# A change to a kernel

A Trainium2 kernel in raw Bass. Each change is traced through the code before it is run; then its result is given, and at the end why.

## The inputs

From the reference program:

~~~python
D_MODEL = 1024
BATCH = 1
SEQ = 256
DEPTH = 1
MEM_LEN = 256
HEAD_DIM = 128
ATTN_HEADS = 6
ATTN_KV_HEADS = 2
ATTN_GROUP = ATTN_HEADS // ATTN_KV_HEADS
WINDOW = 128
BLOCK = 128
ROPE_DIM = HEAD_DIM // 4
ROPE_THETA = 500000.0
LRU_WIDTH = 768
LRU_BLOCKS = 6
LRU_BLOCK_W = LRU_WIDTH // LRU_BLOCKS
CONV_WIDTH = 4
CONV_LEFT = CONV_WIDTH // 2
LRU_C = 8.0
MEM_HEADS = 4
N_BRANCH = 3
PEER_HEADS = 8
PEER_KEYS = 128
PEER_EXPERTS = PEER_KEYS * PEER_KEYS
PEER_QDIM = 256
PEER_HALF = PEER_QDIM // 2
PEER_TOPK = 16
PEER_CHUNK = 128
EPS = 1e-6
NEG_INF = -1e30
ATTN_Q_W = ATTN_HEADS * HEAD_DIM
ATTN_KV_W = ATTN_KV_HEADS * HEAD_DIM
MEM_Q_W = MEM_HEADS * HEAD_DIM
GATE_W = N_BRANCH * D_MODEL
IN_W = ATTN_Q_W + 2 * ATTN_KV_W + 2 * LRU_WIDTH + MEM_Q_W + GATE_W
DEPTH_2 = 2
MIX_WIDTH = 512
N_BRANCH_2 = 4
RET_HEADS = 4
RET_DK = MIX_WIDTH // RET_HEADS
RET_DV = MIX_WIDTH // RET_HEADS
RET_CHUNK = 128
ROPE_BASE = 10000.0
CONV_CH = MIX_WIDTH
CONV_WIDTH_2 = 31
SWA_HEADS = 8
def setup_inputs(seed=0):
    out = dict(first_inputs(seed))
    for name, value in second_inputs(seed + 1).items():
        if name != "x":
            out[name + "_2"] = value
    return out
def setup_inputs(seed=0):
    import zlib
    import numpy as np
    out = dict(_drawn_inputs(seed))
    spreads = {}
    factors = {'attn_sink': 8.0, 'lru_br': 2.734, 'swa_sinks_2': 2.986, 'g_mem': 2.724, 'lru_bi': 2.96}
    for name, (base, spread) in spreads.items():
        noise = np.random.default_rng([zlib.crc32(name.encode()), seed]).standard_normal(out[name].shape)
        drawn = base * np.exp(spread * noise) if base else spread * noise
        out[name] = __import__('jax').numpy.asarray(drawn.astype(out[name].dtype))
    for name, factor in factors.items():
        out[name] = (out[name] * factor).astype(out[name].dtype)
    return out
~~~

## The kernel

This version passes the check below. Parts that the changes do not touch are left out, as marked.

~~~python
import numpy as np
import concourse.bass as bass
from concourse import mybir
ALU = mybir.AluOpType
ACT = mybir.ActivationFunctionType
AXIS_X = mybir.AxisListType.X
F32 = mybir.dt.float32
F32R = mybir.dt.float32r
U32 = mybir.dt.uint32
I32 = mybir.dt.int32
P = 128
TOKENS, D = 256, 1024
TILES = TOKENS // P
# ... lines 14 to 17 left out
Q_HEADS, KV_HEADS, MEM_HEADS = 6, 2, 4
# ... lines 19 to 31 left out
SWA_HEADS, SWA_DIM, SWA_WINDOW = 8, 64, 128
# ... lines 33 to 38 left out
KEEP_WARM = 8
# ... lines 40 to 121 left out
STREAM_BANKS, SIDE = 3, 3
RAW_SLOTS, SPLIT_SLOTS = 3, 4
AHEAD = SPLIT_SLOTS - 1
# ... lines 125 to 143 left out
        self.hi, self.lo = hi, lo
# ... lines 145 to 148 left out
        self.k, self.unit, self.stages = k, 0, set()
# ... lines 150 to 153 left out
        for _ in main:
# ... lines 155 to 175 left out
        self.e, self.sem, self.count = engine, k.sem(name), 0
    def then(self, instruction):
        self.count += 1
        instruction.then_inc(self.sem, 1)
        self.e.wait_ge(self.sem, self.count)
class Kernel:
    def __init__(self, nc, dram, out):
# ... lines 183 to 186 left out
        self.bank = [nc.alloc_psum_tensor(f"stream_bank{i}", [P, 512], F32) for i in range(STREAM_BANKS)]
        self.bank += [nc.alloc_psum_tensor(f"side_bank{i}", [P, 512], F32) for i in range(5)]
        self.free = [self.sem(f"bank_free{i}") for i in range(8)]
        self.uses, self.over, self.bank_of = [0] * 8, {}, {}
# ... lines 191 to 194 left out
    def sem(self, name):
        if name not in self.sems:
            self.sems[name] = self.nc.alloc_semaphore(name)
        return self.sems[name]
    def lo_count(self):
        U = self.place_of
# ... lines 201 to 227 left out
    def pair(self, name, shape, at=None):
        size = 4 * int(np.prod(shape[1:]))
        hi = self.place(name + "_hi", shape, F32R, at)
# ... lines 231 to 236 left out
    def small(self, name, n):
        if name not in self.small_at:
            a = self.smalls_used
            self.smalls_used += n
            assert self.smalls_used <= self.smalls.shape[1], name
            self.small_at[name] = a
        a = self.small_at[name]
        return self.smalls[:, a:a + n]
# ... lines 245 to 247 left out
        self.ident, self.iota, self.inv_freq = base[:, 0:P], base[:, P:2 * P], base[:, 2 * P:2 * P + 1]
        self.ones = self.place("ones", [P, P])
# ... lines 250 to 252 left out
        self.diag = self.place("diag_rms", [P, TILES, P])
# ... lines 254 to 266 left out
        self.memT = self.pair("memT", [P, KD, TOKENS], at=self.top - 2 * 16 * 4 * TOKENS)
# ... lines 268 to 275 left out
        at = self.addr(self.gates)
        self.x_in = self.place("x_in", [P, TILES, D], at=at)
        self.m_in = self.place("m_in", [P, TILES, D], at=at + 8192)
        self.squares = self.place("squares", [P, TILES, D], at=at + 16384)
        self.km = self.place("km", [P, MEM_HEADS, TOKENS])
        self.vm = self.place("vm", [P, TILES, MIX])
# ... lines 282 to 287 left out
        self.lru_t = self.place("t1", [P, 2, TOKENS])
        self.rope_c, self.rope_s = self.place("rope_c", [P, TOKENS]), self.place("rope_s", [P, TOKENS])
        self.pos_i = self.place("pos_i", [P, TOKENS], I32, at=self.addr(self.lru_b))
# ... lines 291 to 309 left out
        at = [ex + TOPK_AT]
# ... lines 311 to 334 left out
        at, c = 0, {}
# ... lines 336 to 370 left out
        at = self.addr(self.gates2)
# ... lines 372 to 375 left out
STATS = {n: i + 1 for i, n in enumerate(("nm", "nx", "nf", "nl", "n1.0", "n2.0", "n1.1", "n2.1"))}
TURNS = {n: 4 * i for i, n in enumerate(("nm", "nx", "nf", "n1.0", "n2.0", "n1.1", "n2.1"))}
# ... lines 378 to 380 left out
class Head:
    def __init__(self, k, kind, h, layer=0):
        self.kind, self.h = kind, h
        if kind == "swa":
# ... lines 385 to 387 left out
            rows = slice(half * SWA_DIM, (half + 1) * SWA_DIM)
# ... lines 389 to 428 left out
def pe_program(k):
    nc, pe = k.nc, k.nc.tensor
    mm, U, at = nc.tensor.matmul, k.place_of, Rounds(k)
    unit_mm, tm_mm = k.sem("unit_mm"), k.sem("tm_mm")
    rotation, turn, tm_count = [0, 1, 2], [0], [0]
    k.mm_done = {}
    def take(b, label):
        if k.uses[b]:
            pe.wait_ge(k.free[b], k.uses[b])
        k.uses[b] += 1
        k.over[label] = (k.free[b], k.uses[b])
        k.bank_of[label] = b
        return k.bank[b]
    def mm3(out, l, r, start, stop):
        mm(out, l.hi, r.hi, start=start, stop=False)
        mm(out, l.hi, r.lo, start=False, stop=False)
        return mm(out, l.lo, r.hi, start=False, stop=stop)
    def unit(n):
# ... lines 447 to 449 left out
    def fm_unit(key, i, rhs, chunks, outs=1, ready=None):
        n = U[key, i]
        w = unit(n)
        bank = take(rotation[turn[0] % len(rotation)], (key, i))
# ... lines 454 to 461 left out
        last.then_inc(unit_mm, 1)
        at.unit = n + 1
    def tm_unit(key, i, lhs, first, chunks, width, banks, start, stop, ready=None):
        n = U[key, i]
        w = unit(n)
        wd = min(width, 512)
        ends = [(t, h) for t in range(TILES) for h in range(len(banks[t]))]
        for c in range(chunks):
            if ready is not None:
                pe.wait_ge(*ready(first + c))
            for t, h in ends:
# ... lines 473 to 475 left out
                if stop and c == chunks - 1:
                    if (t, h) == ends[-1]:
                        k.mm_done[key, i, t, h] = (unit_mm, n + 1)
                    else:
                        last.then_inc(tm_mm, 1)
                        tm_count[0] += 1
                        k.mm_done[key, i, t, h] = (tm_mm, tm_count[0])
        last.then_inc(unit_mm, 1)
# ... lines 484 to 502 stand in the diff
        return lambda c: k.over[name, c // 2]
    def token_major(key, units, chunks, width, lhs, ready=None):
        banks = [[take(SIDE + t, (key, t))] for t in range(TILES)]
        for u in range(units):
            tm_unit(key, u, lhs, u * chunks, chunks, width, banks, u == 0, u == units - 1, ready)
            yield
    def head(s, ready):
        bank = take(SIDE + s.place % 2, ("score", s.number))
        for sem, count in ready:
            pe.wait_ge(sem, count)
        for (t, k0, kn), (a, _) in zip(s.segments, s.where):
            last = mm(bank[:, a:a + kn], s.q(t), s.k(k0, kn), start=True, stop=True)
# ... lines 515 to 519 left out
        bank = take(SIDE + 2, ("turn", s.number))
        pe.wait_ge(k.sem("normed"), s.number + 1)
        for (t, k0, kn), (a, _) in zip(s.segments, s.where):
            for j in range(kn // P):
                c = (k0 // P + j) * TOKENS + t * P
                last = nc.tensor.transpose(bank[:, c:c + P], s.S[:, a + j * P:a + (j + 1) * P], k.ident)
        last.then_inc(k.sem("turned"), 1)
        yield
        bank = take(SIDE + 3, ("head", s.number))
# ... lines 529 to 531 left out
        for i, kt in enumerate(order):
            a, n = min(s.blocks[kt]) * P, len(s.blocks[kt]) * P
            last = mm(bank[:, a:a + n], s.v(kt), s.PT[:, kt * TOKENS + a:kt * TOKENS + a + n],
# ... lines 535 to 537 left out
    def project_out(key, lhs, ready):
        for half in range(2):
            banks = [[take(SIDE + 2 * half + t, (key, half, t))] for t in range(TILES)]
            for u in range(4):
                tm_unit(key, half * 4 + u, lhs, 2 * u, 2, 512, banks, u == 0, u == 3, ready if half == 0 else None)
    def mixer():
# ... lines 544 to 553 stand in the diff
        def lru_gates(i):
            for kind in range(2):
                bank = take(SIDE + 4, ("lru", i, kind))
                pe.wait_ge(k.sem("lru_conv"), LRU_BLOCKS)
                if i == 0:
                    pe.wait_ge(k.sem("landed_lru_w"), 16)
                for d in range(2):
                    last = mm(bank[:, d * TOKENS:(d + 1) * TOKENS], k.lru_w[:, (kind * 2 + d) * 6 + i, :], k.xc[:, i, :],
# ... lines 562 to 586 left out
        def rope():
            for c in ROPE_ORDER:
                while not at.reached("qk", c):
                    yield
                bank = take(SIDE + 2 + ROPE_ORDER.index(c) % 2, ("rope", c))
# ... lines 592 to 594 left out
                mm(bank[:, 0:TOKENS], k.swap1, k.qk[:, c, :], start=True, stop=True).then_inc(k.sem("rope_mm"), 1)
                yield
            yield
        def attention():
            while not at.reached("qm", MEM_HEADS - 1) or "rope_tables" not in at.stages:
                yield
            yield from pipeline([head(Head(k, "mem", h), [k.over["qm", h], k.over["km", h], k.over["vm", 1]])
                                 for h in range(MEM_HEADS)])
            at.stages.add("p_mem")
            yield from rope()
# ... lines 605 to 613 stand in the diff
                yield
            yield from token_major("va", 2, 4, 256, k.hT, chunks_of("nx"))
            for key, n in MIXER_FM:
                for i in range(n):
# ... lines 618 to 624 left out
            for key, n, first, chunks in SPANS:
# ... lines 626 to 629 left out
                else:
                    pe.wait_ge(*k.over["head", MEM_HEADS - 1 if key == "p_mem" else HEADS_MIXER - 1])
# ... lines 632 to 638 left out
    def peer():
        keep_warm("nf")
        for _ in norm_turns(k.X, "nf"):
            pass
        for i in range(2 * PEER_HEADS):
            fm_unit("peer_q", i, k.h2T, KD, ready=chunks_of("nf") if i == 0 else None)
        def scores(t):
            for b4 in range(4):
                bank = take(SIDE + b4, ("scores", t, b4))
                for j in range(4):
                    i = 4 * b4 + j
                    last = mm(bank[:, j * P:(j + 1) * P], k.queries[:, i, t * P:(t + 1) * P], k.sub_keys[:, i, :],
                              start=True, stop=True)
                last.then_inc(k.sem("scores_mm"), 1)
        def turn_slots(t):
            bank = take(SIDE + 4, ("slots", t))
            pe.wait_ge(k.sem("slots_picked"), t + 1)
            for j in range(3):
                last = nc.tensor.transpose(bank[:, j * P:(j + 1) * P],
                                           k.picked[:, j, :, :].rearrange("p a b -> p (a b)"), k.ident)
            last.then_inc(k.sem("slots_turned"), 1)
        def spread_gates(g):
            bank = take(SIDE + g % 2, ("gates", g))
# ... lines 662 to 690 left out
    def layer(l):
        name = lambda s: f"{s}.{l}"
        keep_warm(name("n1"))
        for _ in norm_turns(k.X, name("n1")):
# ... lines 695 to 758 left out
        def retention():
            for c in range(8):
# ... lines 761 to 768 left out
                mm(bank[:, 0:TOKENS], k.swap2, k.rqk[:, c, :], start=True, stop=True).then_inc(k.sem("rot_mm"), 1)
# ... lines 770 to 774 left out
        def retention_head(h):
# ... lines 776 to 789 left out
            mm(bank[:, P:2 * P], scores[:, 2 * P:3 * P], v(1), start=False, stop=True).then_inc(k.sem("ret_y"), 1)
# ... lines 791 to 803 left out
        def swa_square_sum(i):
# ... lines 805 to 807 left out
            mm(bank[:, 0:TOKENS], k.half_ones, k.swa_t[:, i % 2, :], start=True, stop=True).then_inc(k.sem("swa_sum"), 1)
# ... lines 809 to 879 left out
        for _ in norm_turns(k.X, name("n2")):
# ... lines 881 to 894 left out
def act_program(k):
    nc, act = k.nc, k.nc.scalar
    activation, U, at = nc.scalar.activation, k.place_of, Rounds(k)
    unit_mm, own = k.sem("unit_mm"), Own(k, act, "act_own")
    def hi(n):
        if n >= len(k.plan):
            return
        w = k.width(n)
        act.wait_ge(k.sem(f"landed_raw{n % RAW_SLOTS}"), 16 * (n // RAW_SLOTS + 1))
        if n >= SPLIT_SLOTS:
            act.wait_ge(unit_mm, n - SPLIT_SLOTS + 1)
        activation(k.unit_hi[n % SPLIT_SLOTS][:, 0:w], k.raw[n % RAW_SLOTS][:, 0:w], ACT.Copy).then_inc(k.sem("unit_hi"), 1)
    def advance(key, i):
        n = U[key, i]
        hi(n + AHEAD)
        at.unit = n + 1
        return n
    def evict(key, i, dst, func=ACT.Copy, **kw):
        n = advance(key, i)
        b = k.bank_of[key, i]
        act.wait_ge(unit_mm, n + 1)
        activation(dst, k.bank[b][:, 0:TOKENS], func, **kw).then_inc(k.free[b], 1)
    def evict_token_major(key, dst, width, func=ACT.Copy):
        for t in range(TILES):
            act.wait_ge(unit_mm, at.unit)
            activation(dst[:, t, :], k.bank[SIDE + t][:, 0:width], func).then_inc(k.free[SIDE + t], 1)
    def norm_squares(name, x, ready, junk):
        sq = k.small(name + "_sq", 2 * TILES)
        if ready[0][0] == (0, 0):
            act.wait_ge(k.sem("ones_set"), 1)
            activation(k.small(name + "_t", 1), k.ones[:, 0:1], ACT.Sqrt)
        for (t, h), (sem, count) in ready:
# ... lines 927 to 930 left out
    def norm_stats(name, x, ready, junk):
        norm_squares(name, x, ready, junk).then_inc(k.sem("norm_squares"), 1)
        r = k.small(name + "_r", TILES)
        act.wait_ge(k.sem("norm_sums"), STATS[name])
        activation(r, r, ACT.Sqrt, scale=1.0 / D).then_inc(k.sem("norm_roots"), 1)
    def norm_hi(name, gcol, out):
        for k2 in range(KD // 2):
            act.wait_ge(k.sem("norm_turned"), TURNS[name] + k2 + 1)
            for j in range(2):
                c = 2 * k2 + j
                last = activation(out.hi[:, c, :], k.bank[SIDE + k2][:, j * TOKENS:(j + 1) * TOKENS], ACT.Identity,
                                  scale=k.col(gcol, c))
            last.then_inc(k.sem("norm_hi"), 1)
            yield
    def split_hi(dst, src, sem, scale=1.0):
        activation(dst, src, ACT.Copy, scale=scale).then_inc(k.sem(sem), 1)
    def head(s):
# ... lines 948 to 951 left out
        src, scale = (k.bank[b], s.scale) if s.bias is None else (s.S, 1.0)
        for i, (a, kn) in enumerate(s.where):
            last = activation(s.S[:, a:a + kn], src[:, a:a + kn], ACT.Exp, bias=s.mx[:, i:i + 1], scale=scale,
                              accum_out=s.den[:, i:i + 1])
        if s.bias is None:
            last.then_inc(k.free[b], 1)
# ... lines 958 to 961 left out
        for i, (a, kn) in enumerate(s.where):
            last = activation(s.S[:, a:a + kn], s.S[:, a:a + kn], ACT.Identity, scale=s.den[:, i:i + 1])
# ... lines 964 to 971 left out
        last.then_inc(k.free[SIDE + 2], 1)
        yield
        act.wait_ge(k.sem("pv"), s.number + 1)
        split_hi(s.out.hi, k.bank[SIDE + 3][s.rows, 0:TOKENS], "head_hi")
# ... lines 976 to 994 stand in the diff
            yield
            yield
            yield
            act.wait_ge(k.sem("angles"), 1)
# ... lines 999 to 1003 left out
            activation(ya, ya, ACT.Exp, scale=-1.0).then_inc(k.sem("lam_exp"), 1)
            for _ in range(5):
                yield
            at.stages.add("smalls")
        def lru_gates(i):
            j, bank = i % LRU_BATCH, k.bank[SIDE + 4]
            for kind in range(2):
# ... lines 1011 to 1017 left out
                for d in range(2):
                    last = activation(dst[:, j, d, :], bank[:, d * TOKENS:(d + 1) * TOKENS], ACT.Tanh, scale=0.5,
                                      bias=hb[:, kind * 12 + d * 6 + i:kind * 12 + d * 6 + i + 1])
                last.then_inc(k.free[SIDE + 4], 1)
                if kind == 0:
                    act.wait_ge(*k.over["lru", i, 0])
                    for func, to in ((ACT.Tanh, b_), (ACT.Exp, a_)):
                        for d in range(2):
                            c = c8[:, d * 6 + i:d * 6 + i + 1]
                            activation(to[:, j, d, :], a_[:, j, d, :], func, scale=c, bias=c)
                yield
            yield
        def lru():
# ... lines 1031 to 1035 left out
            for half in range(LRU_BLOCKS // LRU_BATCH):
# ... lines 1037 to 1040 left out
                activation(b_[:, :, :, :], b_[:, :, :, :], ACT.Sqrt, scale=-0.5).then_inc(k.sem("lru_roots"), 1)
# ... lines 1042 to 1044 left out
                for i in blocks:
                    yield
                    act.wait_ge(k.sem("lru_gated"), i + 1)
                    split_hi(k.branch.hi[:, 6 + i, :], k.lru_t[:, 0, :], "lru_hi")
# ... lines 1049 to 1056 left out
        def attention():
            while not at.reached("qm", MEM_HEADS - 1) or "rope_tables" not in at.stages:
                yield
            act.wait_ge(unit_mm, U["vm", 3] + 1)
            yield from pipeline([head(Head(k, "mem", h)) for h in range(MEM_HEADS)])
            at.stages.add("p_mem")
            yield from rope()
            yield from pipeline([head(Head(k, "attn", h)) for h in range(Q_HEADS)])
# ... lines 1065 to 1076 stand in the diff
                advance("va", u)
                yield
            evict_token_major("va", k.v_a, 256)
            for i in range(LRU_BLOCKS):
                evict("xl", i, k.xl[:, i, CONV_LEFT:CONV_LEFT + TOKENS])
                yield
            for i in range(MEM_HEADS):
                evict("qm", i, k.qm[:, i, :])
                yield
            for i in range(8):
                evict("qk", i, k.qk[:, i, :])
                yield
            for i in range(LRU_BLOCKS):
                evict("gl", i, k.gl[:, i, :], ACT.Gelu_apprx_tanh)
# ... lines 1091 to 1094 left out
            for i in range(24):
                evict("gate", i, k.gates[:, i, :], ACT.Tanh, scale=0.5, bias=hgb[:, i:i + 1])
                yield
            for key, n, first, chunks in SPANS:
                while key not in at.stages:
                    yield
                for i in range(KD // (2 if chunks == 4 else 1)):
                    advance(key, i)
                    if key == "p_lru":
                        act.wait_ge(*k.over[key, i])
                        split_hi(k.hT.hi[:, i, :], k.gates[:, 2 * KD + i, :], "merged_hi", 0.5)
# ... lines 1106 to 1109 left out
    def peer():
# ... lines 1111 to 1115 left out
        for _ in norm_hi("nf", "g_ffn", k.h2T):
            pass
        for i in range(2 * PEER_HEADS):
            evict("peer_q", i, k.queries[:, i, :])
        def score_rows(t):
            for b4 in range(4):
                act.wait_ge(k.sem("scores_mm"), 4 * t + b4 + 1)
                activation(k.scores[t][:, 4 * b4:4 * b4 + 4, :],
                           k.bank[SIDE + b4][:, :].rearrange("p (a k) -> p a k", a=4), ACT.Copy).then_inc(k.free[SIDE + b4], 1)
# ... lines 1125 to 1128 left out
        def slot_columns(t):
# ... lines 1130 to 1133 left out
            activation(k.gate_hi[:, cols], k.slot_T[:, 2, cols], ACT.Copy).then_inc(k.free[SIDE + 4], 1)
        def first_keys(g, half):
# ... lines 1136 to 1145 left out
            activation(hot[:, 0:tokens, :], away[:, 0:tokens, :], ACT.Relu, scale=-1.0, bias=1.0).then_inc(
                k.sem("first_hot"), 1)
        def evict_gated(r):
            b, m = k.bank_of["peer_u", r], tokens_gated(r)
            act.wait_ge(unit_mm, U["peer_u", r] + 1)
# ... lines 1151 to 1157 left out
            last.then_inc(k.free[b], 1)
        def expert_hi(j):
            if j == 0:
                act.wait_ge(unit_mm, U["peer_u", KEYS - 1] + 1)
# ... lines 1162 to 1164 left out
            if j >= 3:
                act.wait_ge(unit_mm, U["peer_v", j - 3] + 1)
# ... lines 1167 to 1190 left out
    def layer(l):
# ... lines 1192 to 1198 left out
        for _ in norm_hi(name("n1"), name("norm1"), k.hT2):
# ... lines 1200 to 1205 left out
        def convolution():
# ... lines 1207 to 1222 left out
            activation(var, var, ACT.Sqrt).then_inc(k.sem("conv_roots"), 1)
# ... lines 1224 to 1231 left out
        def gating_norm():
            while not at.reached(name("gv"), 3):
                yield
            for t in range(TILES):
# ... lines 1236 to 1238 left out
                activation(ag[:, 1:2], ag[:, 1:2], ACT.Sqrt).then_inc(k.sem("gelu_v_root"), 1)
# ... lines 1240 to 1262 left out
        def retention_head(h):
# ... lines 1264 to 1269 left out
            activation(var, var, ACT.Sqrt).then_inc(k.sem("ret_root"), 1)
# ... lines 1271 to 1287 left out
        def swa():
# ... lines 1289 to 1294 left out
            activation(k.swa_var[:, :, :], k.swa_var[:, :, :], ACT.Sqrt).then_inc(k.sem("swa_roots"), 1)
# ... lines 1296 to 1372 left out
        for _ in norm_hi(name("n2"), name("norm2"), k.hT2):
            pass
        for i in range(KF):
            n = advance(name("gt"), i)
            act.wait_ge(unit_mm, n + 1)
            if i >= 2:
                act.wait_ge(k.sem("hidden_lo"), KF * l + i - 1)
            activation(k.t1[:, i % 2, :], k.bank[k.bank_of[name("gt"), i]][:, 0:TOKENS], ACT.Tanh, scale=0.5).then_inc(
# ... lines 1381 to 1383 left out
            split_hi(k.hidden.hi[:, i, :], k.t2[:, i % 2, :], "hidden_hi", 0.5)
# ... lines 1385 to 1390 left out
def dve_program(k):
    nc, dve, V = k.nc, k.nc.vector, k.nc.vector
    U, at, own = k.place_of, Rounds(k), Own(k, dve, "dve_own")
    unit_mm, unit_hi, unit_lo = k.sem("unit_mm"), k.sem("unit_hi"), k.sem("unit_lo_dve")
# ... lines 1395 to 1402 left out
    def advance(key, i):
        n = U[key, i]
        lo(n + AHEAD)
        at.unit = n + 1
        return n
    def norm_sums(name):
        sq, r = k.small(name + "_sq", 2 * TILES), k.small(name + "_r", TILES)
        dve.wait_ge(k.sem("norm_squares"), STATS[name])
        V.scalar_tensor_tensor(r, sq[:, 0:TILES], EPS * D, sq[:, TILES:], ALU.add, ALU.add).then_inc(k.sem("norm_sums"), 1)
        dve.wait_ge(k.sem("norm_roots"), STATS[name])
        own.then(V.reciprocal(r, r))
# ... lines 1414 to 1420 stand in the diff
        last.then_inc(k.sem("norm_diag"), 1)
    def norm_lo(name, gcol, out):
        for k2 in range(KD // 2):
            dve.wait_ge(k.sem("norm_hi"), TURNS[name] + k2 + 1)
            for j in range(2):
                c = 2 * k2 + j
                last = V.scalar_tensor_tensor(out.lo[:, c, :], k.bank[SIDE + k2][:, j * TOKENS:(j + 1) * TOKENS],
                                              k.col(gcol, c), out.hi[:, c, :], ALU.mult, ALU.subtract)
            last.then_inc(k.free[SIDE + k2], 1)
            yield
    def half_lo(dst, src, hi, hi_done, lo_done):
        dve.wait_ge(*hi_done)
        V.scalar_tensor_tensor(dst, src, 0.5, hi, ALU.mult, ALU.subtract).then_inc(k.sem(lo_done), 1)
    def head(s):
        yield
        bank, label, n = k.bank[SIDE + s.place % 2], ("score", s.number), len(s.where)
# ... lines 1437 to 1440 left out
        if s.bias is not None:
            src = s.S
            for i, (a, kn) in enumerate(s.where):
                last = V.scalar_tensor_tensor(s.S[:, a:a + kn], bank[:, a:a + kn], s.scale, s.bias(i), ALU.mult, ALU.add)
            last.then_inc(k.free[SIDE + s.place % 2], 1)
# ... lines 1446 to 1451 left out
        else:
            last = V.tensor_scalar(s.mx, s.mx, -s.scale, None, ALU.mult)
# ... lines 1454 to 1456 left out
        if s.sink is not None:
            dve.wait_ge(k.sem("exped"), s.number - MEM_HEADS + 1)
# ... lines 1459 to 1465 left out
        V.tensor_tensor(s.out.lo, k.bank[SIDE + 3][s.rows, 0:TOKENS], s.out.hi, ALU.subtract).then_inc(k.free[SIDE + 3], 1)
        yield
    def add_out(key, res):
        for half in range(2):
            for u in range(4 - half):
                advance(key, half * 4 + u)
            for t in range(TILES):
                cols = slice(half * 512, (half + 1) * 512)
                dve.wait_ge(*k.mm_done[key, half * 4 + 3, t, 0])
                V.tensor_tensor(k.X[:, t, cols], k.bank[SIDE + 2 * half + t][:, :], res[:, t, cols], ALU.add).then_inc(
                    k.free[SIDE + 2 * half + t], 1)
    def add_wide(key, last_unit):
        for t in range(TILES):
            for h in range(2):
                cols = slice(h * 512, (h + 1) * 512)
                dve.wait_ge(*k.mm_done[key, last_unit, t, h])
                V.tensor_tensor(k.X[:, t, cols], k.bank[SIDE + 2 * t + h][:, :], k.X[:, t, cols], ALU.add).then_inc(
                    k.free[SIDE + 2 * t + h], 1)
# ... lines 1484 to 1487 left out
    def gated_sum(gate, bank, label, outs):
        dve.wait_ge(unit_mm, U[label] + 1)
        b = k.bank_of[label]
        V.scalar_tensor_tensor(gate, gate, 1.0, bank[:, 0:outs * TOKENS].rearrange("p (a t) -> p a t", a=outs),
                               ALU.add, ALU.mult).then_inc(k.free[b], 1)
        dve.wait_ge(*k.over[label])
# ... lines 1494 to 1506 stand in the diff
        hgb, hb, c8, ya = k.small("hgb", 24), k.small("hb", 24), k.small("c8", 12), k.small("ya", 12)
# ... lines 1508 to 1513 stand in the diff
            at.stages.add("inputs_read")
        def tables():
            two_pi = 2 * np.pi
            c1 = 6.28125
# ... lines 1518 to 1522 left out
            dve.wait_ge(k.sem("landed_pos"), 16)
            V.memset(k.rope_s[:, :], 0.0)
            V.memset(k.rope_c[:, :], 1.0)
            own.then(V.tensor_copy(ang, k.pos_i[:, :]))
# ... lines 1527 to 1545 left out
            for _ in range(4):
# ... lines 1547 to 1563 left out
        def lru_scan(i):
# ... lines 1565 to 1569 left out
                                 ALU.add).then_inc(k.sem("lru_scanned"), 1)
            yield
            dve.wait_ge(k.sem("lru_scanned"), i + 1)
            own.then(V.tensor_tensor(t1[:, 0, :], t1[:, 0, :], t1[:, 1, :], ALU.add))
# ... lines 1574 to 1583 stand in the diff
        def lru():
            yield from tables()
            for i in range(LRU_BLOCKS):
                while not at.reached("xl", i):
                    yield
# ... lines 1589 to 1608 left out
        def rope():
            turned = lambda i: k.bank[SIDE + 2 + i % 2][:, 0:TOKENS]
            def add(i):
                c = ROPE_ORDER[i]
                dve.wait_ge(k.sem("rope_mul"), i + 1)
                V.tensor_tensor(k.qk[:, c, :], k.qk[:, c, :], turned(i), ALU.add).then_inc(k.free[SIDE + 2 + i % 2], 1)
# ... lines 1615 to 1626 left out
        def attention():
            while not at.reached("qm", MEM_HEADS - 1) or "rope_tables" not in at.stages:
                yield
            yield from pipeline([head(Head(k, "mem", h)) for h in range(MEM_HEADS)])
            at.stages.add("p_mem")
            yield from rope()
            dve.wait_ge(k.sem("landed_mix_consts"), 16)
# ... lines 1634 to 1643 stand in the diff
                for i in range(n):
                    advance(key, i)
                    yield
            while "smalls" not in at.stages:
# ... lines 1648 to 1651 left out
            for place, (key, n, first, chunks) in enumerate(SPANS):
# ... lines 1653 to 1657 left out
                for i in range(KD // outs):
                    advance(key, i)
                    gate = k.gates[:, n * KD + i * outs:n * KD + (i + 1) * outs, :]
                    total, b = k.gates[:, 2 * KD + i, :], k.bank_of[key, i]
# ... lines 1662 to 1664 left out
                    else:
                        dve.wait_ge(unit_mm, U[key, i] + 1)
                        own.then(V.scalar_tensor_tensor(product, gate[:, 0, :], 1.0, product, ALU.add, ALU.mult))
                        V.tensor_tensor(total, total, product, ALU.add).then_inc(k.free[b], 1)
                        dve.wait_ge(*k.over[key, i])
                    if key == "p_lru":
                        half_lo(k.hT.lo[:, i, :], total, k.hT.hi[:, i, :], (k.sem("merged_hi"), i + 1), "merged_lo")
# ... lines 1672 to 1681 left out
    def peer():
        norm_diag("nf")
        advance("w_out", 7)
        for _ in norm_lo("nf", "g_ffn", k.h2T):
            pass
# ... lines 1687 to 1766 left out
        def expert_lo(j):
            dve.wait_ge(k.sem("expert_hi"), j + 1)
            ep = k.epair[j % 3]
            V.tensor_tensor(ep.lo[:, :], k.experts[:, j, :], ep.hi[:, :], ALU.subtract).then_inc(k.sem("expert_lo"), 1)
# ... lines 1771 to 1802 left out
    def layer(l):
# ... lines 1804 to 1809 left out
        for _ in norm_lo(name("n1"), name("norm1"), k.hT2):
            pass
# ... lines 1812 to 1816 left out
        def bias_tables():
            for _ in range(5):
                yield
            dve.wait_ge(k.sem("bias_mm"), 1)
            V.tensor_tensor(k.bias_rows[0:SWA_HEADS, :], k.bank[SIDE + 2][0:SWA_HEADS, 0:SKEW],
                            k.bias_consts[0:SWA_HEADS, SKEW:], ALU.add).then_inc(k.free[SIDE + 2], 1)
            yield
            for _ in range(2 * SWA_HEADS):
                yield
            at.stages.add("bias")
        def convolution():
# ... lines 1828 to 1853 left out
            V.tensor_scalar(var, bank[:, TOKENS:2 * TOKENS], 1.0 / MIX, EPS, ALU.mult, ALU.add).then_inc(k.free[SIDE + 4], 1)
            at.stages.add(name("conv_stats"))
            yield
            yield
            dve.wait_ge(k.sem("conv_roots"), l + 1)
            own.then(V.reciprocal(var, var))
            yield
# ... lines 1861 to 1869 stand in the diff
            for t in range(TILES):
                v, n = k.gv[:, t, :], TILES * l + t + 1
                st, ag = k.small(f"gst{t}", 6), k.small(f"gag{t}", 2)
                dve.wait_ge(*k.over[name("gv"), t])
# ... lines 1874 to 1884 left out
        def gating():
            while not at.reached(name("gu"), KM - 1) or name("conv_stats") not in at.stages:
                yield
            for i in range(KM):
                u, n = k.gu[:, i, :], KM * l + i + 1
                yield
# ... lines 1891 to 1899 stand in the diff
                V.tensor_tensor(k.rqk[:, c, :], k.rqk[:, c, :], turned(c), ALU.add).then_inc(k.free[SIDE + 2 + (c + 1) % 2], 1)
            turned = lambda c: k.bank[SIDE + 2 + (c + 1) % 2][:, 0:TOKENS]
            for c in range(8):
                while not at.reached(name("rqk"), c):
# ... lines 1904 to 1916 left out
        def retention_head(h):
# ... lines 1918 to 1923 left out
            V.tensor_tensor(scores[:, TOKENS:TOKENS + P], b[:, TOKENS:TOKENS + P], k.decay[:, h, 0:P],
                            ALU.mult).then_inc(k.free[SIDE + 2], 1)
# ... lines 1926 to 1928 left out
            st, ag = k.small(f"rst{h}", 6 * TILES), k.small(f"rag{h}", 2 * TILES)
# ... lines 1930 to 1947 left out
            last.then_inc(k.free[SIDE + 3], 1)
            yield
            while not at.reached(name("ga"), h):
                yield
            yield
            ga = k.ga[:, h, :]
            dve.wait_ge(*k.over[name("ga"), h])
# ... lines 1955 to 1963 stand in the diff
            dve.wait_ge(k.sem("swa_sum"), 5 * l + i + 1)
            V.tensor_scalar(k.swa_var[:, i, :], k.bank[SIDE + i % 2][:, 0:TOKENS], 1.0 / SWA_DIM, EPS, ALU.mult,
                            ALU.add).then_inc(k.free[SIDE + i % 2], 1)
            yield
# ... lines 1968 to 1989 left out
        def main():
# ... lines 1991 to 1993 left out
            for i in range(KM):
# ... lines 1995 to 1997 left out
                dve.wait_ge(unit_mm, n + 1)
                V.scalar_tensor_tensor(cu, k.cv[:, i, :], 1.0, k.bank[k.bank_of[label]][:, 0:TOKENS], ALU.add,
                                       ALU.mult).then_inc(k.free[k.bank_of[label]], 1)
# ... lines 2001 to 2011 left out
            for place, n in enumerate(BRANCH_ORDER):
# ... lines 2013 to 2016 left out
                for i in range(KD // 2):
# ... lines 2018 to 2026 left out
                    else:
                        dve.wait_ge(unit_mm, U[label] + 1)
                        own.then(V.scalar_tensor_tensor(product, gate, 1.0, product, ALU.add, ALU.mult))
                        V.tensor_tensor(total, total, product, ALU.add).then_inc(k.free[b], 1)
# ... lines 2031 to 2050 left out
        for _ in norm_lo(name("n2"), name("norm2"), k.hT2):
            pass
        for i in range(KF):
# ... lines 2054 to 2056 left out
            V.scalar_tensor_tensor(u, k.t1[:, i % 2, :], 1.0, k.bank[k.bank_of[gt]][:, 0:TOKENS], ALU.add,
                                   ALU.mult).then_inc(k.free[k.bank_of[gt]], 1)
            dve.wait_ge(*k.over[gt])
            n = advance(*up)
            dve.wait_ge(unit_mm, n + 1)
            V.tensor_tensor(u, u, k.bank[k.bank_of[up]][:, 0:TOKENS], ALU.mult).then_inc(k.free[k.bank_of[up]], 1)
            half_lo(k.hidden.lo[:, i, :], u, k.hidden.hi[:, i, :], (k.sem("hidden_hi"), KF * l + i + 1), "hidden_lo")
# ... lines 2064 to 2070 left out
def pool_program(k):
    nc, pool, G = k.nc, k.nc.gpsimd, k.nc.gpsimd
    U, at, own = k.place_of, Rounds(k), Own(k, pool, "pool_own")
# ... lines 2074 to 2083 left out
    def advance(key, i):
        n = U[key, i]
        lo(n + AHEAD)
        at.unit = n + 1
    def units(*keys):
        for key, n in keys:
# ... lines 2090 to 2131 left out
        for _ in units(("w_out", 8)):
            pass
    def peer():
        for _ in units(("peer_q", 2 * PEER_HEADS), ("peer_u", KEYS)):
            pass
        for _ in units(("peer_v", KEYS)):
            pass
    def layer(l):
# ... lines 2140 to 2159 left out
        def own_channels():
            for _ in range(CONV_STEPS_FIRST):
# ... lines 2162 to 2178 left out
        for _ in units((name("w_out"), 8)):
            pass
# ... lines 2181 to 2183 left out
        for _ in units((name("ffn_out"), KF)):
            pass
# ... lines 2186 to 2189 left out
def sp_program(k):
    nc, sp, a, U = k.nc, k.nc.sync, k.dram, k.place_of
# ... lines 2192 to 2197 left out
    def load_until(n):
        while loaded[0] < n:
            load(loaded[0])
            loaded[0] += 1
    def fetch(dst, src, landed):
        dma(dst, src).then_inc(k.sem(landed), 16)
    def layer_weights(l):
        fetch(k.ws[:, :], a["gmlp_ws"][l], "landed_ws")
        fetch(k.lnb[:, :], a["gmlp_ln"][l], "landed_lnb")
        fetch(k.bs[0:1, :], a["gmlp_bs"][l:l + 1, :], "landed_bs")
# ... lines 2208 to 2218 stand in the diff
    fetch(k.x_res[:, :, :], a["x"], "landed_x_res")
    load_until(U["peer_q", 0] + 6)
    sp.wait_ge(k.sem("norm_turned"), TURNS["nf"] + KD // 2)
    sp.wait_ge(k.sem("norm_hi"), TURNS["nf"] + KD // 2)
    fetch(k.sub_keys[:, :, :], a["sub_keys"].rearrange("p (a k) -> p a k", a=2 * PEER_HEADS), "landed_sub_keys")
    x_scratch = nc.dram_tensor("x_scratch", [P, TILES, D], F32, kind="Internal").ap()
    pieces = [(t, slice(h * 512, (h + 1) * 512)) for t in range(TILES) for h in range(2)]
    sp.wait_ge(k.sem("norm_squares"), STATS["nf"])
    for i, (t, cols) in enumerate(pieces):
        load_until(U["peer_u", 0] + 8 + i)
        fetch(x_scratch[:, t, cols], k.X[:, t, cols], "landed_x_out")
    load_until(U["peer_v", 0] + 4)
    sp.wait_ge(k.sem("gates_mm"), 2 * GROUPS)
    sp.wait_ge(k.sem("landed_x_out"), 16 * 2 * TILES)
    for i, (t, cols) in enumerate(pieces):
        load_until(U["peer_v", 0] + 4 + i)
        fetch(k.X[:, t, cols], x_scratch[:, t, cols], "landed_x_back")
    load_until(U["peer_v", 0] + 10)
    sp.wait_ge(k.sem("unit_mm"), U["peer_u", KEYS - 1] + 1)
    fetch(k.g_final[:, :], a["g_final"], "landed_g_final")
    load_until(U["cg.0", 0] + 6)
    sp.wait_ge(k.sem("x_final"), 4)
    fetch(k.lc[:, :], a["layer_consts"], "landed_layer_consts")
    layer_weights(0)
    fetch(k.bias_consts[:, :], a["bias_consts"], "landed_bias_consts")
    fetch(k.rel_bias[0:BUCKETS, :], a["rel_bias"], "landed_bias_consts")
    load_until(U["cg.0", 0] + 12)
    scratch = nc.dram_tensor("bias_scratch", [SWA_HEADS, SKEW], F32, kind="Internal").ap()
    sp.wait_ge(*k.over[("bias",)])
    fetch(scratch, k.bias_rows[0:SWA_HEADS, :], "landed_bias_rows")
    load_until(U["cg.0", 0] + 18)
    sp.wait_ge(k.sem("landed_bias_rows"), 16)
    skewed = bass.AP(tensor=scratch.tensor, offset=scratch.offset + 1, ap=[[1, P], [SKEW, SWA_HEADS], [1, 2 * P]])
    fetch(k.bias[:, :, :], skewed, "landed_bias")
    for l in range(1, LAYERS):
        load_until(U[f"cg.{l}", 0] + 6)
# ... lines 2255 to 2258 left out
    load_until(len(k.plan))
    last = f"ffn_out.{LAYERS - 1}"
# ... lines 2261 to 2266 left out
SOURCES = (
    ("km", "w_km", 4), ("vm", "w_vm", 4), ("va", "w_va", 2), ("xl", "w_xl", 6), ("qm", "w_qm", 4),
# ... lines 2269 to 2275 left out
    for key, array, n in SOURCES:
# ... lines 2277 to 2284 left out
        for key in ("cg", "ca", "rqk", "rv", "ga", "gv", "sk", "sq", "sv", "gu", "gate"):
# ... lines 2286 to 2302 left out
def lay_out(inp):
# ... lines 2304 to 2316 left out
    cut = lambda i, j=None: w[:, o[i]:o[i + 1 if j is None else j]]
# ... lines 2318 to 2334 left out
    def rows(x):
# ... lines 2336 to 2344 left out
        cut = lambda i: w[:, o[i]:o[i + 1]]
# ... lines 2346 to 2384 left out
~~~

## The check

Each version is built for the chip and then run in the instruction-level simulator with its race detector on. The run must end, and the outputs must be finite and agree with the reference within bounds. A version can fail by a data race, a semaphore race, a deadlock, NaN or inf, wrong values, a read of memory that it has not written, or a refusal by the build. The simulator fills memory that was never written with NaN and refuses most reads of bytes that still belong to an earlier tile.

## Change 1, to the kernel above

~~~diff
--- before.py
+++ after.py
@@ -484,19 +484,19 @@
         at.unit = n + 1
     def keep_warm(name):
         bank = take(SIDE + 4, ("warm", name))
-        for _ in range(KEEP_WARM):
+        for _ in range(KEEP_WARM // 2 if name == "nm" else KEEP_WARM):
             last = mm(bank[:, 0:TOKENS], k.ident, k.warm, start=True, stop=True)
         last.then_inc(k.free[SIDE + 4], 1)
-    def norm_turns(x, name):
+    def norm_turns(x, name, scaled=True):
         for k2 in range(KD // 2):
             bank = take(SIDE + k2, (name, k2))
-            if k2 == 0:
+            if k2 == 0 and scaled:
                 pe.wait_ge(k.sem("norm_diag"), STATS[name] - (STATS[name] > STATS["nl"]))
             for j in range(2):
                 for t in range(TILES):
                     c = 2 * k2 + j
                     last = mm(bank[:, j * TOKENS + t * P:j * TOKENS + (t + 1) * P], x[:, t, c * P:(c + 1) * P],
-                              k.diag[:, t, :], start=True, stop=True)
+                              k.diag[:, t, :] if scaled else k.ident, start=True, stop=True)
             last.then_inc(k.sem("norm_turned"), 1)
             yield
     def chunks_of(name):
@@ -544,10 +544,11 @@
         pe.wait_ge(k.sem("landed_base"), 32)
         keep_warm("nm")
         pe.wait_ge(k.sem("landed_m_in"), 16)
-        for _ in norm_turns(k.m_in, "nm"):
+        for _ in norm_turns(k.m_in, "nm", scaled=False):
             pass
         def token_norm():
-            yield
+            for _ in range(2):
+                yield
             pe.wait_ge(k.sem("landed_x_in"), 16)
             yield from norm_turns(k.x_in, "nx")
             at.stages.add("inputs_read")
@@ -605,9 +606,17 @@
             yield from pipeline([head(Head(k, "attn", h), [k.over["rope", h], k.over["rope", 6 + h // 3], k.over["va", 1]])
                                  for h in range(Q_HEADS)])
             at.stages.add("p_attn")
+        def memory_rows():
+            bank = take(SIDE + 4, ("memory_rows",))
+            pe.wait_ge(k.sem("norm_diag"), STATS["nm"])
+            for t in range(TILES):
+                last = mm(bank[:, t * P:(t + 1) * P], k.ones[:, :], k.diag[:, t, :], start=True, stop=True)
+            last.then_inc(k.sem("memory_rows"), 1)
         def main():
             for i in range(MEM_HEADS):
                 fm_unit("km", i, k.memT, KD, ready=chunks_of("nm") if i == 0 else None)
+                if i == 1:
+                    memory_rows()
                 yield
             yield from token_major("vm", 4, 2, 512, k.memT)
             while "inputs_read" not in at.stages:
@@ -976,19 +985,24 @@
         yield
     def mixer():
         halves = [(t, h) for t in range(TILES) for h in range(2)]
+        act.wait_ge(k.sem("ones_set"), 1)
+        activation(k.small("root_t", 1), k.ones[:, 0:1], ACT.Sqrt)
         act.wait_ge(k.sem("landed_base"), 32)
+        memory = norm_hi("nm", "g_mem", k.memT)
+        hi(0)
+        next(memory)
+        next(memory)
+        hi(1)
+        next(memory)
+        next(memory)
+        hi(2)
         norm_stats("nm", k.m_in, [(th, (k.sem("landed_m_in"), 16)) for th in halves], k.squares)
-        memory = norm_hi("nm", "g_mem", k.memT)
-        for n in range(AHEAD):
-            hi(n)
-            next(memory)
-        for _ in memory:
-            pass
         hgb, hb, c8, ya = k.small("hgb", 24), k.small("hb", 24), k.small("c8", 12), k.small("ya", 12)
         a_, b_, i_ = k.lru_a, k.lru_b, k.lru_i
         def token_norm():
             norm_stats("nx", k.x_in, [(th, (k.sem("landed_x_in"), 16)) for th in halves], k.squares)
-            yield
+            for _ in range(2):
+                yield
             yield from norm_hi("nx", "g_mix", k.hT)
             at.stages.add("inputs_read")
         def tables():
@@ -1065,12 +1079,16 @@
             at.stages.add("p_attn")
         def main():
             for i in range(MEM_HEADS):
-                evict("km", i, k.km[:, i, :])
+                advance("km", i)
                 yield
             for u in range(4):
                 advance("vm", u)
                 yield
-            evict_token_major("vm", k.vm, 512)
+            act.wait_ge(k.sem("norm_diag"), STATS["nm"])
+            for t in range(TILES):
+                act.wait_ge(unit_mm, at.unit)
+                activation(k.vm[:, t, :], k.bank[SIDE + t][:, 0:512], ACT.Identity,
+                           scale=k.small("nm_r", TILES)[:, t:t + 1]).then_inc(k.free[SIDE + t], 1)
             while "inputs_read" not in at.stages:
                 yield
             for u in range(2):
@@ -1414,7 +1432,9 @@
         return r
     def norm_diag(name):
         r = norm_sums(name)
-        if TURNS[name]:
+        if name == "nx":
+            dve.wait_ge(k.sem("memory_rows"), 1)
+        elif TURNS[name]:
             dve.wait_ge(k.sem("norm_turned"), TURNS[name])
         for t in range(TILES):
             last = V.tensor_scalar(k.diag[:, t, :], k.ident, r[:, t:t + 1], None, ALU.mult)
@@ -1494,13 +1514,13 @@
     def mixer():
         V.memset(k.ones[:, :], 1.0).then_inc(k.sem("ones_set"), 1)
         dve.wait_ge(k.sem("landed_base"), 32)
-        norm_diag("nm")
         memory = norm_lo("nm", "g_mem", k.memT)
         for n in range(AHEAD):
             lo(n)
             next(memory)
         for _ in memory:
             pass
+        norm_diag("nm")
         V.memset(k.xl[:, :, 0:CONV_LEFT], 0.0)
         own.then(V.memset(k.xl[:, :, CONV_LEFT + TOKENS:k.xl_w], 0.0))
         lam = k.col("lam", 0, 12)
@@ -1508,6 +1528,7 @@
         yb, z = k.small("yb", 12), k.small("z", 12)
         a_, b_, i_, t1 = k.lru_a, k.lru_b, k.lru_i, k.lru_t
         def token_norm():
+            yield
             norm_diag("nx")
             yield
             yield from norm_lo("nx", "g_mix", k.hT)
@@ -1574,10 +1595,10 @@
             if i == 0:
                 dve.wait_ge(*k.over["gl", LRU_BLOCKS - 1])
             V.tensor_tensor(t1[:, 0, :], t1[:, 0, :], k.gl[:, i, :], ALU.mult).then_inc(k.sem("lru_gated"), 1)
+            yield
             dve.wait_ge(k.sem("lru_hi"), i + 1)
             V.tensor_tensor(k.branch.lo[:, 6 + i, :], t1[:, 0, :], k.branch.hi[:, 6 + i, :], ALU.subtract).then_inc(
                 k.sem("lru_lo"), 1)
-            yield
         def gelu_gate():
             while not at.reached("gl", LRU_BLOCKS - 1):
                 yield
@@ -1634,10 +1655,22 @@
             yield from pipeline([head(Head(k, "attn", h)) for h in range(Q_HEADS)])
             at.stages.add("p_attn")
         def main():
-            for key, n in (("km", MEM_HEADS), ("vm", 4)):
-                for i in range(n):
-                    advance(key, i)
-                    yield
+            rows, i_rms = k.bank[SIDE + 4][:, 0:TOKENS], k.lru_t[:, 0, :]
+            for i in range(MEM_HEADS):
+                advance("km", i)
+                if i == 1:
+                    dve.wait_ge(k.sem("memory_rows"), 1)
+                    own.then(V.tensor_copy(i_rms, rows))
+                for j in ((), (0, 1), (2,), (3,))[i]:
+                    b = k.bank_of["km", j]
+                    dve.wait_ge(unit_mm, U["km", j] + 1)
+                    V.tensor_tensor(k.km[:, j, :], k.bank[b][:, 0:TOKENS], i_rms, ALU.mult).then_inc(k.free[b], 1)
+                if i == 1:
+                    dve.wait_ge(*k.over["km", 0])
+                yield
+            for i in range(4):
+                advance("vm", i)
+                yield
             while "inputs_read" not in at.stages:
                 yield
             for key, n in (("va", 2),) + MIXER_FM:
@@ -1861,9 +1894,9 @@
             for i in range(KM):
                 u, n = k.cv[:, i, :], KM * l + i + 1
                 V.tensor_tensor(u, u, var, ALU.mult).then_inc(k.sem("conv_normed"), 1)
+                yield
                 dve.wait_ge(k.sem("conv_hi"), n)
                 V.tensor_tensor(k.ys.lo[:, 4 + i, :], u, k.ys.hi[:, 4 + i, :], ALU.subtract).then_inc(k.sem("conv_lo"), 1)
-                yield
         def gating_norm():
             while not at.reached(name("gv"), 3):
                 yield
@@ -1891,9 +1924,9 @@
                 dve.wait_ge(*k.over[name("gu"), i])
                 dve.wait_ge(k.sem("gating_mm"), n)
                 V.tensor_tensor(u, k.bank[SIDE + 4][:, 0:TOKENS], u, ALU.mult).then_inc(k.free[SIDE + 4], 1)
+                yield
                 dve.wait_ge(k.sem("gating_hi"), n)
                 V.tensor_tensor(k.ys.lo[:, 8 + i, :], u, k.ys.hi[:, 8 + i, :], ALU.subtract).then_inc(k.sem("gating_lo"), 1)
-                yield
         def retention():
             def add(c):
                 dve.wait_ge(k.sem("rot_mul"), 8 * l + c + 1)
@@ -1955,9 +1988,9 @@
             dve.wait_ge(k.sem("ret_turned"), g + 1)
             V.scalar_tensor_tensor(ga, b[:, 0:TOKENS], k.col(name("gn"), h), ga, ALU.mult, ALU.mult).then_inc(
                 k.free[SIDE + 2], 1)
+            yield
             dve.wait_ge(k.sem("ret_hi"), g + 1)
             V.tensor_tensor(k.ys.lo[:, h, :], ga, k.ys.hi[:, h, :], ALU.subtract).then_inc(k.sem("ret_lo"), 1)
-            yield
         def swa_square_sum(i):
             yield
             yield
@@ -2208,11 +2241,12 @@
     fetch(k.cols[:, :], a["cols"], "landed_base")
     fetch(k.base[:, :], a["base_consts"], "landed_base")
     fetch(k.m_in[:, :, :], a["mem"], "landed_m_in")
-    load_until(2)
+    load_until(3)
     fetch(k.x_in[:, :, :], a["x"], "landed_x_in")
-    load_until(3)
+    fetch(k.pos_i[:, :], a["positions"], "landed_pos")
+    load_until(5)
     fetch(k.mix_consts[:, :], a["mix_consts"], "landed_mix_consts")
-    fetch(k.pos_i[:, :], a["positions"], "landed_pos")
+    load_until(U["va", 0])
     fetch(k.lru_w[:, :, :], a["lru_w"].rearrange("p (a e) -> p a e", a=24), "landed_lru_w")
     load_until(U["p_attn", 0] + 6)
     sp.wait_ge(k.sem("pv"), HEADS_MIXER)
~~~

### Trace

1. Inventory, in diff order.
- PE `keep_warm`: 4 matmuls for "nm" in place of 8; bank SIDE+4 = 7.
- PE `norm_turns`: `scaled` flag; unscaled uses `k.ident` and drops the `norm_diag` wait.
- PE mixer: `norm_turns(k.m_in, "nm", scaled=False)`; `token_norm` yields twice first.
- PE `memory_rows`: takes bank 7, waits `norm_diag`, multiplies `k.ones` by `k.diag`, increments `memory_rows`; called after km unit 1.
- ACT mixer: early Sqrt into small `root_t`; `norm_hi` and `hi(0..2)` ahead of `norm_stats`; `token_norm` yields twice.
- ACT main: km eviction becomes `advance`; vm eviction scaled by `nm_r`.
- DVE `norm_diag`: for "nx" waits `memory_rows`; in the mixer "nm" moves after `norm_lo`; one more yield in `token_norm`.
- DVE main: copies bank 7 to `i_rms` = `k.lru_t[:, 0, :]`, evicts km by multiply.
- DVE: yields moved ahead of the `*_hi` waits in lru, convolution, gating and retention.
- SP: load order of `pos_i`, weights, `mix_consts`, `lru_w`.

2. Warm-up bank. PE `take(7, ("warm","nm"))` finds uses 0, so there is no wait; uses becomes 1. The last of four matmuls increments `k.free[7]` to 1. `KEEP_WARM // 2` is 4, so `last` exists. The bank is balanced here.

3. Unscaled turn. `x[:, t, c*P:(c+1)*P]` as stationary and the identity as moving gives the transpose of m. The wait for `landed_m_in` 16 precedes it, and `landed_base` 32 precedes use of `k.ident`. Four increments of `norm_turned` follow, matching TURNS nm = 0 to 4. ACT `norm_hi` waits 1..4, DVE `norm_lo` waits `norm_hi` 1..4 and frees banks 3..6. All counts are as before.

4. Could ACT's new order block? `hi(0)` waits `landed_raw0`; SP issues m_in and then `load_until(3)`, filling three raw slots without needing ACT. `next(memory)` four times covers KD//2 = 4, and no code follows the loop inside the generator. Then `norm_stats("nm")` waits `norm_sums` >= 1. DVE reaches `norm_diag("nm")` after its `norm_lo`, which needs only ACT's four `norm_hi` increments, already issued. No cycle arises. `root_t` is written from `k.ones` after `ones_set`, so it reads written bytes.

5. Is the arithmetic right? Stationary ones and moving diag(r) give every output partition the row r[token]; columns t*P.. cover 256 tokens. km is feature-major with tokens along the free dimension, so multiplying by that row is right. vm is token-major, so the [P,1] scale `nm_r[:, t:t+1]` is right. `nm_r` is rewritten by the reciprocal under `own.then`, and ACT waits `norm_diag` >= 1, which follows it. The scaling commutes with both projections.

6. Order on `k.diag`. It is written for "nm", read by `memory_rows`, and rewritten for "nx" only after `dve.wait_ge(k.sem("memory_rows"), 1)`. PE completes its matmuls in program order and the increment sits on the last one, so both reads are finished. That orders the overwrite.
PE `memory_rows` comes after km 1, which needs units 0 and 1; DVE and Pool between them issued `lo(0..2)` before main. PE's `token_norm` holds two yields, so the nx turns cannot come ahead of the second main trip. No cycle here.

7. DVE km trips. i=0: advance only. i=1: advance, wait `memory_rows` 1, copy bank 7 into `i_rms`, own wait, then j=0 on bank 0 and j=1 on bank 1, each after `unit_mm`, each incrementing its stream bank's `free`. i=2: j=2 on bank 2. i=3: j=3 on bank 0 again. PE takes bank 0 for km 3 after `free[0]` >= 1, supplied at trip i=1. Each km bank is released exactly once. The multiply has one PSUM input, which the Trainium skill allows for VectorE. Whether `tables()` also uses `lru_t[:, 0, :]` between i=1 and i=3 lies in lines left out.

8. Who releases bank 7 after `memory_rows`? PE's `take(SIDE + 4, ("memory_rows",))` waits `free[7]` >= 1 (given by the warm-up) and sets uses[7] = 2. The matmuls then do `last.then_inc(k.sem("memory_rows"), 1)`, which is a different semaphore. The reader is `own.then(V.tensor_copy(i_rms, rows))`. `Own.then` does `instruction.then_inc(self.sem, 1)` with `self.sem = k.sem("dve_own")`, and no other increment. The `free[b]` increments in the same loop have b = `k.bank_of["km", j]`, drawn from `rotation` [0, 1, 2]. No added line in the diff increments `k.free[SIDE + 4]`, while the diff adds one take of it.

9. Follow that to the next take. `lru_gates(0)`, kind 0, does `take(SIDE + 4, ("lru", 0, 0))`. uses[7] is 2, so PE issues `pe.wait_ge(k.free[7], 2)`. The value is 1. The later releases of this bank, such as ACT's `last.then_inc(k.free[SIDE + 4], 1)` in its `lru_gates`, follow the matmuls of takes that PE has not yet issued. So PE stalls, and PE is a single in-order stream: everything after it (projections, attention) stalls too.

10. Could a surplus release in left-out code supply the missing one? The warm-up releases its own use, and printed users such as lru gates, slots and gating pair one take with one increment. A surplus before the first lru take would have let an earlier wait pass early in the passing code. If a left-out take of bank 7 came between, it would meet the same wait for 2. The printed lines show none that gives an unpaired increment, so the stall stands.

11. Remaining places. The moved yields keep each wait before its `lo` write; `t1[:, 0, :]` in `lru_scan` is read for the lo part after the yield, and the next `lru_scan` follows in the same generator, so it is not rewritten in between by that generator. The SP order: `pos_i` needs no new wait beyond the old ones; `load_until(5)` needs slots freed by hi and lo of units 0 and 1, issued in the preludes; `load_until(U["va",0])` = 8 needs units up to 4, split at km 1. These proceed.

12. Weighing. The one fault found is the use of bank 7 that nothing releases: PE waits for `free[7]` >= 2 with 1 ever delivered, on every schedule. The possible overlap of `i_rms` with the tables' scratch is unseen and secondary. The forecast is that the run stops in the mixer at the first lru gate matmul, with ACT and DVE then waiting on PE.

Verdict before the run: it deadlocks (chance of passing: 5 in 100).

### Result

The version deadlocked.

~~~text
DeadlockException: Deadlock detected!
simulate(): machine quiescent with 29 timeline(s) still parked — deadlock:
  core 0 I-17191: parked on SemWait { wait: SyncWait { sync_type: semaphore, id: 120, ant_name: Some("lru_mm"), wait_mode: sem_ge_imm, wait_value: Some(1), wait_reg: None }, receive_overhead_ns: 4 }
  core 0 I-21858: parked on SemWait { wait: SyncWait { sync_type: semaphore, id: 107, ant_name: Some("bank_free7"), wait_mode: sem_ge_imm, wait_value: Some(4), wait_reg: None }, receive_overhead_ns: 7 }
  core 0 I-26586: parked on SemWait { wait: SyncWait { sync_type: semaphore, id: 163, ant_name: Some("unit_hi"), wait_mode: sem_ge_imm, wait_value: Some(21), wait_reg: None }, receive_overhead_ns: 35 }
[cut]
~~~

## Trying a fix

Steps 8 and 9 found it: `memory_rows` takes bank 7 unreleased. `lru_mm` >= 1 lacks the first gate matmul; `bank_free7` >= 4 matches the release of `("lru", 0, 1)`. PE's wait for 2 likely stands in the cut part. The copy, the bank's only reader, must release it.

~~~diff
--- before.py
+++ after.py
@@ -1661,5 +1661,6 @@
                 if i == 1:
                     dve.wait_ge(k.sem("memory_rows"), 1)
-                    own.then(V.tensor_copy(i_rms, rows))
+                    V.tensor_copy(i_rms, rows).then_inc(k.free[SIDE + 4], 1)
+                    dve.wait_ge(*k.over[("memory_rows",)])
                 for j in ((), (0, 1), (2,), (3,))[i]:
                     b = k.bank_of["km", j]
~~~

The copy raises `bank_free7` from 1 to 2, which is what the first lru take waits for. DVE's wait for the same 2 still puts the finished copy before the multiplies. Later increments follow PE's wait for 2, so they cannot race with this wait. The remaining risk is a fault hidden behind the stall, such as the use of `lru_t` as scratch in the left-out part of `tables()`. That risk is moderate, so a pass is the likelier outcome. Chance of passing: 80 in 100.

The patched version passed the check.

The run confirms that one release on the copy clears the deadlock and that no further fault stops the check; the patched version was not run on a chip. The patch cures the fault. The wait on `k.over[("memory_rows",)]` replaces the one in `own.then`, so DVE gains no wait. The first lru take now waits for the copy, an order that the reuse of the bank needs. No part of the change is given up. The worry about `tables()`, a guess at left-out lines, did not show as a fault in the run.

## Why change 1 failed

The rule is in the code: `take` waits for one release per earlier use of its bank, on that bank's own `free` semaphore. Before the change, the printed takes of this bank each had a release, such as the last matmul of `keep_warm` or the last gate `Tanh` of each kind in ACT's `lru_gates`. A chip would hang too (not run): no instruction can deliver the missing count, and the Trainium skill's guide to debugging hangs lists unsatisfiable semaphore waits as a cause.

The trace in hindsight. The forecast was right, and steps 8 and 9 decided it.

Step 10 could not see the left-out lines; the deadlock settles that no surplus release filled the gap. Step 6 leaned on the left-out scheduling of the generators. Step 7 left open whether `lru_t[:, 0, :]` is scratch elsewhere: the patched version keeps that placement and passed the check, which settles it for the simulator, not for a chip.

To carry over. When a change adds a `take` of a counted PSUM bank, find the one instruction that increments that bank's own `free` semaphore once the last access of that use is done (the last read or, where nothing reads the bank, the last matmul, as in `keep_warm`); an increment of another semaphore, such as the one in `own.then`, does not count.
